# A change to a kernel

A Trainium2 kernel in raw Bass. Each change is traced through the code before it is run; then its result is given, and at the end why.

## The inputs

From the reference program:

~~~python
D_MODEL = 1024
BATCH = 1
SEQ = 128
DEPTH = 1
DEC_BATCH = 1
DEC_SEQ = 512
PAST_LEN = 128
GRID_W = 64
N_HEADS = 6
HEAD_DIM = 64
V_DIM = 2 * HEAD_DIM
ATTN_QK_WIDTH = N_HEADS * 2 * HEAD_DIM
ATTN_V_WIDTH = N_HEADS * V_DIM
N_FOURIER_GROUPS = 4
FOURIER_GROUP_DIM = 64
FOURIER_WIDTH = N_FOURIER_GROUPS * FOURIER_GROUP_DIM
IN_WIDTH = 2 * ATTN_QK_WIDTH + ATTN_V_WIDTH + FOURIER_WIDTH + 2 * D_MODEL
N_EXPERTS = 16
CAPACITY_FACTOR = 2
D_FF = 2816
ROPE_THETA = 10000.0
Q_BLOCK = 128
EPS = 1e-6
SUBLN_EPS = 1e-5
N_MOD = 6
kernel_name = 'hybrid_diffusion_diffattn_fnet_ec'
_drawn_inputs = setup_inputs
def setup_inputs(seed: int = 0) -> dict:
    key = jax.random.key(seed)
    ks = jax.random.split(key, 32)
    f32 = jnp.float32
    nrm = lambda k, shape, s: jax.random.normal(k, shape, f32) * s
    return {
        'x_prompt': nrm(ks[0], (BATCH, SEQ, D_MODEL), 1.0),
        'x_sample': nrm(ks[1], (DEC_BATCH, DEC_SEQ, D_MODEL), 1.0),
        'c': nrm(ks[2], (DEC_BATCH, D_MODEL), 1.0),
        'cache_k': nrm(ks[3], (DEC_BATCH, DEPTH, N_HEADS, PAST_LEN, 2 * HEAD_DIM), 1.0),
        'cache_v': nrm(ks[4], (DEC_BATCH, DEPTH, N_HEADS, PAST_LEN, V_DIM), 1.0),
        'c_ctx': nrm(ks[5], (D_MODEL,), 1.0),
        'w_mod': nrm(ks[6], (DEPTH, D_MODEL, N_MOD * D_MODEL), 0.5 * D_MODEL ** -0.5),
        'b_mod': nrm(ks[7], (DEPTH, N_MOD * D_MODEL), 0.02),
        'g_pre_mix': 1.0 + nrm(ks[8], (DEPTH, D_MODEL), 0.02),
        'g_post_mix': 1.0 + nrm(ks[9], (DEPTH, D_MODEL), 0.02),
        'g_pre_ffn': 1.0 + nrm(ks[10], (DEPTH, D_MODEL), 0.02),
        'g_post_ffn': 1.0 + nrm(ks[11], (DEPTH, D_MODEL), 0.02),
        'w_in': nrm(ks[12], (DEPTH, D_MODEL, IN_WIDTH), D_MODEL ** -0.5),
        'lam_q1': nrm(ks[13], (DEPTH, HEAD_DIM), 0.1),
        'lam_k1': nrm(ks[14], (DEPTH, HEAD_DIM), 0.1),
        'lam_q2': nrm(ks[15], (DEPTH, HEAD_DIM), 0.1),
        'lam_k2': nrm(ks[16], (DEPTH, HEAD_DIM), 0.1),
        'g_subln': 1.0 + nrm(ks[17], (DEPTH, V_DIM), 0.02),
        'w_proj_attn': nrm(ks[18], (DEPTH, ATTN_V_WIDTH, D_MODEL), ATTN_V_WIDTH ** -0.5),
        'w_proj_fourier': nrm(ks[19], (DEPTH, FOURIER_WIDTH, D_MODEL), FOURIER_WIDTH ** -0.5),
        'w_out': nrm(ks[20], (DEPTH, D_MODEL, D_MODEL), D_MODEL ** -0.5),
        'w_router': nrm(ks[21], (DEPTH, D_MODEL, N_EXPERTS), D_MODEL ** -0.5),
        'w_gate': nrm(ks[22], (DEPTH, N_EXPERTS, D_MODEL, D_FF), D_MODEL ** -0.5),
        'w_up': nrm(ks[23], (DEPTH, N_EXPERTS, D_MODEL, D_FF), D_MODEL ** -0.5),
        'w_down': nrm(ks[24], (DEPTH, N_EXPERTS, D_FF, D_MODEL), D_FF ** -0.5),
    }
def setup_inputs(seed=0):
    import zlib
    import numpy as np
    out = dict(_drawn_inputs(seed))
    spreads = {}
    factors = {'g_post_ffn': 8.0, 'lam_k1': 2.902, 'lam_k2': 2.874, 'g_subln': 3.295}
    for name, (base, spread) in spreads.items():
        noise = np.random.default_rng([zlib.crc32(name.encode()), seed]).standard_normal(out[name].shape)
        drawn = base * np.exp(spread * noise) if base else spread * noise
        out[name] = __import__('jax').numpy.asarray(drawn.astype(out[name].dtype))
    for name, factor in factors.items():
        out[name] = (out[name] * factor).astype(out[name].dtype)
    return out
~~~

## The kernel

This version passes the check below. Parts that the changes do not touch are left out, as marked.

~~~python
from contextlib import ExitStack
import math
import numpy as np
import concourse.bass as bass
from concourse import mybir
F32 = mybir.dt.float32
F32R = mybir.dt.float32r
U32 = mybir.dt.uint32
I32 = mybir.dt.int32
ALU = mybir.AluOpType
ACT = mybir.ActivationFunctionType
AXX = mybir.AxisListType.X
P = 128
D = 1024
KD = D // P
LAT = 512
CTX = 128
TOK = LAT + CTX
NT = TOK // P
NL = LAT // P
# ... lines 21 to 27 left out
E_ = 16
# ... lines 29 to 33 left out
CL = 2 * LAT // E_
CC = 2 * CTX // E_
CT = CL + CC
NMOD = 6
# ... lines 38 to 42 left out
RS = 18
CP = 96
# ... lines 45 to 106 left out
def program(nc, a, o):
    w_mod, w_in, w_out = a["w_mod_blocks"], a["w_in_blocks"], a["w_out"][0]
    w_gu, w_gu_rest, w_dn = a["w_gu"], a["w_gu_rest"], a["w_dn"]
    y_prompt, y_sample, new_k, new_v = o
    with ExitStack() as ctx:
        def at(name, off, shape, dt=F32):
            return nc.alloc_sbuf_tensor_at(name, shape, dt, offset=SB0 + off)
# ... lines 114 to 120 stand in the diff
        RING = 135168
        E0 = RING + NT * D * 4
        ring = [at(f"ring{i}", i * 8192 if i < 16 else E0 + 26624 + (i - 16) * 8192, [P, 2048]) for i in range(RS)]
        x1 = at("x1", RING, [P, NT, D])
        zero = at("zero", 98304, [P, D])
        qT = at("qT", 0, [P, H, TOK])
# ... lines 127 to 144 left out
        aT = at("aT", E0, [P, 5, LAT])
        w_pf = [at(f"w_pf{i}", E0 + 10240 + i * 1024, [P, 2, P]) for i in range(2)]
        gq = [at(f"gq{i}", E0 + 12288 + i * 4096, [P, KD, P]) for i in range(3)]
        gq_lo = [at(f"gq_lo{i}", E0 + 12288 + i * 4096, [P, KD, P], F32R) for i in range(3)]
# ... lines 149 to 160 stand in the diff
        assert Z0 + 65536 - 16384 <= 16 * 8192
        fin = at("fin", Z0, [P, NT, D])
        ggrow2 = at("ggrow2", Z0 + 24576, [P, 2, D])
        zfA, zfB = at("zfA", Z0 + 32768, [P, 512]), at("zfB", Z0 + 34816, [64, 512])
        zxA, zxB = at("zxA", Z0 + 36864, [P, 512]), at("zxB", Z0 + 38912, [64, 512])
        zgA, zgB = at("zgA", Z0 + 40960, [P, 512]), at("zgB", Z0 + 43008, [64, 512])
        f_dump = at("f_dump", Z0 + 45056, [P, D])
# ... lines 168 to 175 left out
        wo_sb = at("wo_sb", E0, [P, KD, D])
        M0 = E0 + 32768
        mT = at("mT", M0, [P, KD, TOK])
        wo_hi, wo_lo = at("wo_hi", 0, [P, KD, D], F32R), at("wo_lo", E0, [P, KD, D], F32R)
        mT_hi, mT_lo = at("mT_hi", 72704, [P, KD, TOK], F32R), at("mT_lo", M0, [P, KD, TOK], F32R)
        pr = [at(f"pr{i}", 126976 + i * 2560, [P, TOK]) for i in range(3)] + [at("pr3", 121856, [P, TOK])]
        negm = at("negm", 125952, [P, 2 * NITEM])
# ... lines 183 to 189 stand in the diff
        hid = at("hid", E0 + 14336, [P, 3, 256])
        hidT = [at(f"hidT{i}", E0 + 17408 + i * 3072, [P, 3, GW[i]]) for i in range(NGRP)]
        yb = at("yb", E0 + 43008, [64, 512])
        ggT = at("ggT", E0 + 45056, [2 * KD, P])
        ssz, ssw, rsz = (at(n, E0 + 45568 + 32 * i, [P, 2]) for i, n in enumerate(("ssz", "ssw", "rsz")))
        idx_oB = [at(f"idx_oB{n}", E0 + 46400 + 32 * n, [CC, 1], I32) for n in range(2)]
        fA, fB = at("fA", E0 + 50176, [E_, P]), at("fB", E0 + 50688, [E_, 2, CC])
# ... lines 197 to 203 left out
        topi = at("topi", E0 + 49472, [E_, CT], U32)
        topf = at("topf", E0 + 49792, [E_, CT])
        S0 = [E0 + 53248]
        def small(name, shape, dt=F32):
            off = S0[0]
            S0[0] += (int(np.prod(shape[1:])) * 4 + 31) // 32 * 32
            return at(name, off, shape, dt)
        par = small("par", [P, 225])
        ident, pT = par[:, 0:P], par[:, P:P + 97]
        w_r = small("w_r", [P, KD, E_])
        modT = small("modT", [P, NMOD * KD, 2])
        A1, A2 = small("A1", [P, 2, KD]), small("A2", [P, 2, KD])
        GG1, GG2 = small("GG1", [P, 2, KD]), small("GG2", [P, 2, KD])
        mhalf, one = small("mhalf", [P, 1]), small("one", [P, 1])
        gsub = small("gsub", [P, 1])
        ssx, rsx = small("ssx", [P, NT]), small("rsx", [P, NT])
        ssy, rsy = small("ssy", [P, NT]), small("rsy", [P, NT])
        ss2, rs2 = small("ss2", [P, NT]), small("rs2", [P, NT])
        lsum, lexp, nlam = small("lsum", [P, 2]), small("lexp", [P, 2]), small("nlam", [P, 1])
# ... lines 223 to 230 stand in the diff
        ld_par, ld_tab, ld_cache, ld_dft, ld_wr, ld_wo = (
            sem(n) for n in ("ld_par", "ld_tab", "ld_cache", "ld_dft", "ld_wr", "ld_wo"))
        ld_x = [sem(f"ld_x{t}") for t in range(NT)]
        ld_slab = [sem(f"ld_slab{i}") for i in range(3)]
# ... lines 235 to 247 left out
        mod_done, mod1_ready, mod2_ready = sem("mod_done"), sem("mod1_ready"), sem("mod2_ready")
# ... lines 249 to 253 left out
        s_done, negm_ready, p_ready, a_ready = sem("s_done"), sem("negm_ready"), sem("p_ready"), sem("a_ready")
        aT_done, aT_ev, pv_done, o_taken, ss_done, ss_taken, o_rstd, rT_done, oT_ev = (
            sem(n) for n in ("aT_done", "aT_ev", "pv_done", "o_taken", "ss_done", "ss_taken", "o_rstd", "rT_done", "oT_ev"))
        gate_done, sig_done, pf_ev, pa_done, mg_ev = (
# ... lines 258 to 270 stand in the diff
        mixer_gone, router_gone = sem("mixer_gone"), sem("router_gone")
        w_ld = [sem(f"w_ld{i}") for i in range(RS)]
# ... lines 273 to 280 stand in the diff
            sem(n) for n in ("rows_got", "z_ready", "out_rows"))
        z_sum = sem("z_sum")
        x_rs, y_rs, x1_rs, f_rs = (sem(n) for n in ("x_rs", "y_rs", "x1_rs", "f_rs"))
        p_chain = sem("p_chain")
        v_chain = sem("v_chain")
        x_mul, x_add = sem("x_mul"), sem("x_add")
        N_M1 = 4
        INP = [FW] + 6 * [HALF]
# ... lines 289 to 357 left out
        LATE = list(range(NL)) + [NL]
        def home(t):
            return t if t == NL else NL - 1 - t
        def cond(t):
            return 1 if t == NL else 0
# ... lines 363 to 367 left out
        def val(e, per, c):
            return e[0] * per + (e[1] * per + c)
        def number(e):
            return e[0] + e[1]
        def is_first(e):
            return isinstance(e[0], int) and number(e) == 0
        def is_last(e):
            return isinstance(e[0], int) and number(e) == E_ - 1
# ... lines 376 to 390 left out
        def after(e):
            return (e[0], e[1] + 1)
# ... lines 393 to 405 left out
        def _(sp):
            sp.dma_start(par[:, :], a["small"]).then_inc(ld_par, 16)
            for t in TILES:
                src = a["x_prompt"][0] if t == NL else a["x_sample"][0, t * P:(t + 1) * P]
                sp.dma_start(x1[:, home(t), :], src).then_inc(ld_x[t], 16)
            def load_slab(kind, i):
                dst = slab_of(kind, i)
# ... lines 413 to 422 left out
                else:
# ... lines 424 to 427 left out
                    n, c0 = INP[i], KD * sum(INP[:i])
# ... lines 429 to 471 left out
            for t in LATE:
                src = a["x_prompt"][0] if t == NL else a["x_sample"][0, t * P:(t + 1) * P]
# ... lines 474 to 478 left out
            for n, (kind, e, G, k) in enumerate(FLOW_W):
# ... lines 480 to 483 left out
                dst = ring[n % RS]
# ... lines 485 to 491 left out
            for t in range(NT):
                sp.wait_ge(w_used, FREE + t // 2)
                src = ysum_dram[2 * t * P:2 * (t + 1) * P, :].rearrange("(p n) d -> p (n d)", n=2)
# ... lines 495 to 505 left out
            for t in range(NT):
                sp.wait_ge(f_ready, t + 1)
                dst = y_prompt[0] if t == NL else y_sample[0, t * P:(t + 1) * P]
                sp.dma_start(dst, fin[:, t, :]).then_inc(out_stored, 16)
# ... lines 510 to 514 left out
        def _(pool):
            steps = [0]
            def link(ins):
                steps[0] += 1
                ins.then_inc(p_chain, 1)
                pool.wait_ge(p_chain, steps[0])
# ... lines 521 to 524 left out
            pool.memset(one[:, :], 1.0).then_inc(zero_set, 1)
# ... lines 526 to 528 left out
            for i, t in enumerate(TILES):
                pool.wait_ge(x_sq, i + 1)
                rstd(rsx[:, t:t + 1], ssx[:, t:t + 1], D, EPS).then_inc(x_rs, 1)
            pool.wait_ge(mrow_done, N_M1)
            for t in range(NT):
                dst = ysum_dram[2 * t * P:2 * (t + 1) * P, :].rearrange("(p n) d -> p (n d)", n=2)
                pool.dma_start(dst, zero[:, :]).then_inc(scattered, 16)
# ... lines 536 to 543 left out
            for g in range(NG):
                pool.wait_ge(ss_taken, g + 1)
                n = len(GROUPS[g])
                pool.tensor_tensor(o_rs[:, g, 0:n], o_rs[:, g, 0:n], mhalf[:, :].to_broadcast([P, n]),
                                   ALU.pow).then_inc(o_rstd, 1)
            for i, t in enumerate(LATE):
                pool.wait_ge(y_sq, i + 1)
# ... lines 551 to 588 stand in the diff
                pool.sem_inc(pool_turn, 1)
                pool.tensor_copy(idx_sA[:, :], idxA[:, bass.ds(e, 1)]).then_inc(idxs_set, 1)
                for n in range(2):
                    pool.tensor_copy(idx_sB[n][:, :], idxB[:, n, bass.ds(e, 1)]).then_inc(idxs_set, 1)
                pool.wait_ge(idxs_set, e * 3 + 3)
                pool.sem_inc(pool_turn, 1)
                pool.wait_ge(yr_ready, e * 2 + 2)
                pool.sem_inc(pool_turn, 1)
                scatter()
            for e in (E_ - 2, E_ - 1):
# ... lines 599 to 603 left out
                if e == E_ - 2:
                    pool.wait_ge(yr_ready, 2 * e + 2)
# ... lines 606 to 609 left out
            def rows_of(src, zA, zB):
                for idx, rows in ((idx_sA[:, :], zA[:, :]), (idx_sB[0][:, :], zB[0:CC, :]), (idx_sB[1][:, :], zB[32:32 + CC, :])):
                    pool.indirect_dma_start(rows, None, src[:, :],
                                            bass.IndirectOffsetOnAxis(ap=idx, axis=0)).then_inc(rows_got, 16)
# ... lines 614 to 616 left out
            for t in range(NT):
                pool.wait_ge(f_sq, t + 1)
                rstd(rsx[:, t:t + 1], ssx[:, t:t + 1], D, EPS).then_inc(f_rs, 1)
# ... lines 620 to 635 left out
        def _(pe):
            def mm(out, lhsT, rhs, first, last, **kw):
                return pe.matmul(out, lhsT, rhs, start=first, stop=last, **kw)
# ... lines 639 to 702 left out
            def transposes(j):
# ... lines 704 to 709 left out
                src = zr[j % 3][:, :]
# ... lines 711 to 713 left out
            for u, (kind, n, half, t) in enumerate(UNITS):
# ... lines 715 to 722 left out
                for k in range(KD):
                    hi, lo = hT_hi[:, k, t * P:(t + 1) * P], hT_lo[:, k, t * P:(t + 1) * P]
# ... lines 725 to 749 left out
            for c in range(2):
                for i in range(2 * NL):
                    t, part = divmod(i, 2)
# ... lines 753 to 855 left out
            for m in range(KD):
                if m >= 2:
                    pe.wait_ge(mg_ev, m - 1)
# ... lines 859 to 861 left out
                for k in range(H):
                    last = mm(ps[:, 2 + m % 2, 0:P], w_pa[m][:, k, :], oT[:, k, LAT:TOK], k == 0, k == H - 1)
                last.then_inc(pa_done, 1)
                if m == 0:
                    for n in range(6 * KD - 3, 6 * KD):
                        half_taken(pe, n)
                    for c in range(2):
                        for k in range(KD):
# ... lines 870 to 915 stand in the diff
                pe.wait_ge(aff_ready, i + 1)
                if t == NL:
                    pe.wait_ge(affT_used, 1)
# ... lines 919 to 945 stand in the diff
            pe.transpose(ps[:, 6, 2 * E_:3 * E_], vA[:, :], par[0:E_, 0:E_])
            pe.transpose(ps[0:64, 6, 3 * E_:4 * E_], vB[:, :], par[0:E_, 0:E_]).then_inc(tabT_done, 1)
            pe.wait_ge(tab_set, 1)
# ... lines 949 to 951 left out
            def gate_up(e, G):
                n = 2 * GW[G]
                for k in range(KD):
                    if k == 0 and G == 0:
                        pe.wait_ge(x_add, val(e, 2, 2))
                    if k == 0 and not (is_first(e) and G == 0):
                        pe.wait_ge(hid_ready, val(e, NGRP, G))
# ... lines 959 to 964 left out
            def down(e, G):
                pe.wait_ge(hidT_ready, val(e, NGRP, G + 1))
                if G == 0 and not is_first(e):
                    pe.wait_ge(yr_ready, val(e, 2, 0))
                for c in range(0, GD[G], 2):
                    first, last_ = G == 0 and c == 0, G == 2 and c == GD[G] - 2
                    w = arrived(("d", number(e), G, c))
                    for i in range(2):
                        for x in range(4):
                            h0 = i * D + x // 2 * 512
                            mm(ps[32 * x:32 * x + 32, 3, :], hidT[G][:, x % 2, 32 * (c + i):32 * (c + i) + 32], w[:, h0:h0 + 512],
                               first and i == 0, last_ and i == 1)
                    for x in range(4):
# ... lines 978 to 991 stand in the diff
                    down(before(e), 2)
                gate_up(e, 1)
# ... lines 994 to 1000 stand in the diff
        @block.scalar
        def _(act):
            act.wait_ge(ld_par, 16)
# ... lines 1004 to 1006 left out
            for t in TILES:
                act.wait_ge(ld_x[t], 16)
                act.activation(xn[:, t, :], x1[:, home(t), :], ACT.Square, accum_out=ssx[:, t:t + 1]).then_inc(x_sq, 1)
            def mod_copy(i):
# ... lines 1011 to 1014 left out
                act.activation(mrow[:, :], ps[:, 6 + i % 2, :], ACT.Copy).then_inc(mrow_ready, 1)
# ... lines 1016 to 1018 left out
            for k in range(1, KD, 2):
                act.wait_ge(xT_lat, k + 1)
                act.activation(hT[:, k, 0:LAT], ps[:, k % 4, :], ACT.Identity, bias=modT[:, SH1 + k, 0:1],
                               scale=A1[:, 0, k:k + 1]).then_inc(h_odd, 1)
            act.wait_ge(xT_ctx, 1)
            for k in range(4, KD):
                last = act.activation(hT[:, k, LAT:TOK], ps[:, 4 + k // 4, (k % 4) * P:(k % 4 + 1) * P], ACT.Identity,
                                      bias=modT[:, SH1 + k, 1:2], scale=A1[:, 1, k:k + 1])
            last.then_inc(h_odd, 1)
            def in_high(n, piece):
# ... lines 1029 to 1034 left out
                act.activation(in_hi[n % 2][:, k:k + 2, :], in_slab[n % 2][:, k:k + 2, :], ACT.Copy).then_inc(in_hi_ready, 1)
            act.wait_ge(h_even, KD // 2)
            act.wait_ge(h_odd, KD // 2)
            for t in range(NT):
# ... lines 1039 to 1041 left out
                act.activation(hT_hi[:, :, t * P:(t + 1) * P], hT[:, :, t * P:(t + 1) * P], ACT.Copy).then_inc(hh_ready, 1)
# ... lines 1043 to 1054 left out
            for u, (kind, n, half, t) in enumerate(UNITS):
                if kind == "f" or kind == "v" or t == NL:
                    act.wait_ge(z_done, u + 1)
                if kind == "f":
                    c0, c1 = (0, LAT) if t < NL else (LAT, TOK)
# ... lines 1060 to 1112 left out
            def o_take(g):
# ... lines 1114 to 1119 left out
                act.activation(o_sb[:, 0:w], ps[:, 4, 0:w], ACT.Copy).then_inc(o_taken, 1)
            def half_tanh(n):
# ... lines 1122 to 1126 left out
                if r >= 2 and m >= 1:
                    act.wait_ge(pf_ev, 2 * m - 1 + x)
                buf = t_a[:, m, :] if r < 2 else t_f[:, :]
                act.activation(buf[:, x * HT:(x + 1) * HT], ps[:, 5 + n % 3, 0:HT], ACT.Tanh, scale=0.5).then_inc(sig_done, 1)
# ... lines 1131 to 1149 left out
            for b in range(4):
                act.activation(ggrow[:, b // 2, (b % 2) * 512:(b % 2 + 1) * 512], ps[:, 4 + b, :], ACT.Copy).then_inc(gg_ev, 1)
            def merged_high(m):
                act.wait_ge(mg_ev, m + 1)
                act.wait_ge(gate_done, 6 * KD)
                act.activation(mT_hi[:, m, :], mT[:, m, :], ACT.Copy).then_inc(m_hi, 1)
            def out_high(k):
                act.wait_ge(ld_wo, 16)
                act.activation(wo_hi[:, k, :], wo_sb[:, k, :], ACT.Copy).then_inc(wo_hi_ready, 1)
            for m in range(KD):
                merged_high(m)
                if 2 <= m < 6:
                    out_high(2 * m - 4)
# ... lines 1163 to 1171 stand in the diff
            def x1_square(i):
# ... lines 1173 to 1207 stand in the diff
                    act.wait_ge(hid_ready, val(e, NGRP, G))
                act.activation(sil[:, :, 0:GW[G]], ps[:, 0:3, 0:GW[G]], ACT.Silu).then_inc(sil_ready, 1)
            def result_out(e):
                act.wait_ge(w_used, used_up("d", e, 2))
                act.wait_ge(scattered, val(e, 48, 16 * NT))
                act.activation(yrA[:, :], ps[:, 3, :], ACT.Copy, scale=gA[:, bass.ds(number(e), 1)]).then_inc(yr_ready, 1)
                act.activation(yrB[0:64, :], ps[0:64, 4, :], ACT.Copy,
                               scale=gB[:, bass.ds(number(e), 1)]).then_inc(yb_low, 1)
# ... lines 1216 to 1241 left out
            act.activation(yb[:, :], ps[64:128, 4, :], ACT.Copy).then_inc(yb_low, 1)
# ... lines 1243 to 1248 left out
        def _(dve):
            steps = [0]
            def link(ins):
                steps[0] += 1
                ins.then_inc(v_chain, 1)
                dve.wait_ge(v_chain, steps[0])
# ... lines 1255 to 1375 left out
            def mean_square(g):
                n = len(GROUPS[g])
                dve.wait_ge(ss_done, g + 1)
                dve.tensor_scalar(o_rs[:, g, 0:n], ps[:, 4, 0:n], 1.0 / (2 * DH), SUB_EPS, ALU.mult,
                                  ALU.add).then_inc(ss_taken, 1)
            def normed(g):
# ... lines 1382 to 1384 left out
                if t == NL:
                    out = oT[:, h:h + n, LAT:TOK]
                    dve.scalar_tensor_tensor(out, o_sb[:, 0:n * P].rearrange("p (j q) -> p j q", j=n), gsub[:, 0:1],
                                             ps[:, 4, 0:n * P].rearrange("p (j q) -> p j q", j=n), ALU.mult,
                                             ALU.mult).then_inc(oT_ev, 1)
                else:
                    dve.scalar_tensor_tensor(oT[:, h, 0:LAT], o_sb[:, :], gsub[:, 0:1], ps[:, 4, :], ALU.mult,
                                             ALU.mult).then_inc(oT_ev, 1)
            def fourier_gated(n):
# ... lines 1394 to 1400 left out
                dve.scalar_tensor_tensor(mT[:, m, tok], t_f[:, tok], 1.0, ps[:, 5 + n % 3, 0:HT], ALU.add,
                                         ALU.mult).then_inc(pf_ev, 1)
            for i in range(SLOTS):
# ... lines 1404 to 1417 left out
                    for s in splits(i - 1):
                        gate_low(s, 1)
                for n in halves_done(i, 1):
# ... lines 1421 to 1426 stand in the diff
            def out_low(k):
                dve.wait_ge(wo_hi_ready, k + 1)
                dve.tensor_tensor(wo_lo[:, k, :], wo_sb[:, k, :], wo_hi[:, k, :].bitcast(F32),
                                  ALU.subtract).then_inc(wo_lo_ready, 1)
            dve.wait_ge(sig_done, 4 * KD)
            for m in range(KD):
                dve.wait_ge(pa_done, m + 1)
                gate = t_a[:, m, :]
                if m >= 1:
                    dve.wait_ge(mg_ev, m)
# ... lines 1437 to 1439 left out
                dve.tensor_tensor(mT[:, m, :], mT[:, m, :], t_pa[:, :], ALU.add).then_inc(mg_ev, 1)
# ... lines 1441 to 1446 left out
            def residual(i):
                t = LATE[i]
                b = 2 * (i % 2)
                if i == 0:
                    dve.wait_ge(gg_ev, 4)
                dve.wait_ge(ld_x[t], 32)
                dve.wait_ge(y_rs, i + 1)
                dve.scalar_tensor_tensor(row[i % 2][:, :], ps[:, b:b + 2, :].rearrange("p b n -> p (b n)"),
# ... lines 1455 to 1476 stand in the diff
                dve.tensor_scalar(aff[i % 2][:, :], aff[i % 2][:, :], lrec[:, i:i + 1], None,
                                  ALU.mult).then_inc(aff_ready, 1)
            def choose(work, n, c0, r, more):
                v8, i8 = topv[:, c0 + 8 * r:c0 + 8 * r + 8], topi[:, c0 + 8 * r:c0 + 8 * r + 8]
                link(dve.max(v8, work[:, 0:n]))
# ... lines 1482 to 1497 stand in the diff
            dve.tensor_copy(work[:, :], ps[0:E_, 7, :]).then_inc(affT_used, 1)
# ... lines 1499 to 1521 stand in the diff
                dve.tensor_scalar(fB[:, n, :], topf[:, CL:CT], 2.0, float(n), ALU.mult, ALU.add)
                dve.tensor_copy(vA[:, n * CL:(n + 1) * CL], topv[:, 0:CL])
# ... lines 1524 to 1553 stand in the diff
                if G > 0 or not is_first(e):
                    dve.wait_ge(hidT_ready, val(e, NGRP, G))
                n = GW[G]
                dve.tensor_tensor(hid[:, :, 0:n], sil[:, :, 0:n], ps[:, 0:3, n:2 * n], ALU.mult).then_inc(hid_ready, 1)
            def turned(e, G):
                dve.wait_ge(hid_ready, val(e, NGRP, G + 1))
                dve.transpose(hidT[G][:, :, :], hid[:, :, 0:GW[G]]).then_inc(hidT_ready, 1)
            def result_sum(e):
                dve.wait_ge(w_used, used_up("d", e, 2))
                dve.tensor_copy(yb[:, :], ps[64:128, 4, :]).then_inc(yb_high, 1)
                dve.wait_ge(yb_high, val(e, 1, 1))
                dve.wait_ge(yb_low, val(e, 1, 1))
                dve.scalar_tensor_tensor(yrB[0:64, :], yb[:, :], gB[:, bass.ds(number(e), 1)], yrB[0:64, :],
                                         ALU.mult, ALU.add).then_inc(yr_ready, 1)
# ... lines 1568 to 1584 left out
            def finish(t):
# ... lines 1586 to 1589 left out
                dve.tensor_tensor(fin[:, t, :], fin[:, t, :], x1[:, home(t), :], ALU.add).then_inc(f_ready, 1)
# ... lines 1591 to 1660 left out
~~~

## The check

Each version is built for the chip and then run in the instruction-level simulator with its race detector on. The run must end, and the outputs must be finite and agree with the reference within bounds. A version can fail by a data race, a semaphore race, a deadlock, NaN or inf, wrong values, a read of memory that it has not written, or a refusal by the build. The simulator fills memory that was never written with NaN and refuses most reads of bytes that still belong to an earlier tile.

## Change 1, to the kernel above

~~~diff
--- before.py
+++ after.py
@@ -114,7 +114,7 @@
         def sem(name):
             return ctx.enter_context(nc.semaphore(name))
         ps = ctx.enter_context(nc.psum_tensor("ps", [P, 8, 512], F32))
-        xn_dram = nc.dram_tensor("xn_dram", [TOK, D], F32)
+        xn_dram = nc.dram_tensor("xn_dram", [4 * TOK, 256], F32)
         ysum_dram = nc.dram_tensor("ysum_dram", [2 * TOK, 512], F32)
         x1_dram = nc.dram_tensor("x1_dram", [2 * TOK, 512], F32)
         gg_dram = nc.dram_tensor("gg_dram", [2 * KD, P], F32)
@@ -149,12 +149,16 @@
         gq_hi = [at(f"gq_hi{i}", o_, [P, KD, P], F32R) for i, o_ in enumerate((E0 + 24576, E0 + 28672, E0 + 48128, 0))]
         t_f = at("t_f", 113664, [P, TOK])
         t_a = at("t_a", 93184, [P, KD, TOK])
+        w_g, w_s = (at(n, 113664 + 1024 * i, [P, 2, KD, E_]) for i, n in enumerate(("w_g", "w_s")))
+        s_part, s_row = (at(n, 115712 + 128 * i, [P, 2, E_]) for i, n in enumerate(("s_part", "s_row")))
+        lg = [at(f"lg{i}", 115968 + 64 * i, [P, E_]) for i in range(2)]
         o_sb, o_sq = at("o_sb", 117760, [P, LAT]), at("o_sq", 119808, [P, LAT])
         t_pa = at("t_pa", 117760, [P, TOK])
         o_rs = at("o_rs", 124416, [P, NG, 4])
         B0 = 110592
         ggrow = at("ggrow", 33792, [P, 2, D])
         row = [at(f"row{i}", B0 + 8192 + i * 4096, [P, D]) for i in range(2)]
+        xq = [at(f"xq{i}", 98304 + i * 4096, [P, D]) for i in range(2)]
         h2T = [at(f"h2T{i}", B0 + 16384 + i * 4096, [P, KD, P]) for i in range(2)]
         FREE = (NF // 2 + KD * NGRP) * E_ - RS + 1
         Z0 = (FREE - 1) % RS * 8192
@@ -183,7 +187,9 @@
         psumr = at("psumr", 126208, [P, 2 * NITEM])
         rs = at("rs", 126464, [P, 2 * NITEM])
         nl = at("nl", 126720, [P, NITEM])
-        xe = at("xe", E0, [CT, D])
+        xe = at("xe", E0, [P, 3, 256])
+        xs = at("xs", E0 + 47104, [P, 3, 256])
+        fG = at("fG", E0 + 11264, [E_, 3, 4, 32])
         yrA, yrB = at("yrA", E0 + 4096, [P, 512]), at("yrB", E0 + 6144, [P, 512])
         xeT = at("xeT", E0 + 8192, [P, KD, CP])
         sil = at("sil", E0 + 11264, [P, 3, 256])
@@ -223,8 +229,8 @@
         lneg, lden, lrec = small("lneg", [P, NT]), small("lden", [P, NT]), small("lrec", [P, NT])
         aff = [small(f"aff{i}", [P, E_]) for i in range(2)]
         work_c = small("work_c", [E_, CTX])
-        idxT = small("idxT", [CT, E_], I32)
-        idx_g = small("idx_g", [CT, 1], I32)
+        idxT = small("idxT", [P, 3, E_], I32)
+        idx_g = [small(f"idx_g{g}", [P, 1], I32) for g in range(3)]
         assert SB0 + S0[0] <= 229344, S0[0]
         G_PRE_MIX, G_POST_MIX, G_PRE_FFN, G_POST_FFN, C_COL = 48, 56, 64, 72, 80
         SH1, SC1, GT1, SH2, SC2, GT2 = (KD * i for i in range(NMOD))
@@ -258,13 +264,15 @@
             sem(n) for n in ("gate_done", "sig_done", "pf_ev", "pa_done", "mg_ev"))
         gg_done, gg_ev = sem("gg_done"), sem("gg_ev")
         m_hi, m_lo, wo_hi_ready, wo_lo_ready = (sem(n) for n in ("m_hi", "m_lo", "wo_hi_ready", "wo_lo_ready"))
-        y_done, y_sq, y_used, x1_ready, x1_sq, x2_ready, x2_T = (
-            sem(n) for n in ("y_done", "y_sq", "y_used", "x1_ready", "x1_sq", "x2_ready", "x2_T"))
+        y_done, y_sq, y_used, x1_ready, x1_sq, x1_T = (
+            sem(n) for n in ("y_done", "y_sq", "y_used", "x1_ready", "x1_sq", "x1_T"))
         h2_a, h2_v, lg_done, lneg_ready, lexp_ready, aff_ready, affT_done, affT_used = (
             sem(n) for n in ("h2_a", "h2_v", "lg_done", "lneg_ready", "lexp_ready", "aff_ready", "affT_done", "affT_used"))
         x2_stored = [sem(f"x2_stored{i}") for i in range(2)]
-        top_ready, topT_done, idx_ready = sem("top_ready"), sem("topT_done"), sem("idx_ready")
+        wr_ready, shift_done = sem("wr_ready"), sem("shift_done")
+        idx_ready = sem("idx_ready")
         w_used = sem("w_used")
+        xq_ready = sem("xq_ready")
         hidT_ready = sem("hidT_ready")
         tab_ready, tabT_done, tab_set = sem("tab_ready"), sem("tabT_done"), sem("tab_set")
         yb_low, yb_high = sem("yb_low"), sem("yb_high")
@@ -273,8 +281,8 @@
         idxg_set, idxs_set, gathered, scattered = (
             sem(n) for n in ("idxg_set", "idxs_set", "gathered", "scattered"))
         pool_turn = sem("pool_turn")
-        xeT_done, sil_ready, hid_ready, yr_ready = (
-            sem(n) for n in ("xeT_done", "sil_ready", "hid_ready", "yr_ready"))
+        xs_ready, sil_ready, hid_ready, yr_ready = (
+            sem(n) for n in ("xs_ready", "sil_ready", "hid_ready", "yr_ready"))
         f_sq, f_ready, out_stored = (sem(n) for n in ("f_sq", "f_ready", "out_stored"))
         x1_stored, gg_set, gg_stored, gg_loaded = (sem(n) for n in ("x1_stored", "gg_set", "gg_stored", "gg_loaded"))
         rows_got, z_ready, out_rows = (
@@ -551,38 +559,42 @@
                 rstd(rsy[:, i:i + 1], ssy[:, i:i + 1], D, EPS).then_inc(y_rs, 1)
                 pool.wait_ge(x1_sq, i + 1)
                 rstd(rs2[:, i:i + 1], ss2[:, i:i + 1], D, EPS).then_inc(x1_rs, 1)
-                pool.wait_ge(x2_ready, i + 1)
-                pool.dma_start(xn_dram[t * P:(t + 1) * P, :], row[i % 2][:, :]).then_inc(x2_stored[i % 2], 16)
+                pool.wait_ge(xq_ready, i + 1)
+                dst = xn_dram[4 * t * P:4 * (t + 1) * P, :].rearrange("(p x) d -> p (x d)", x=4)
+                pool.dma_start(dst, xq[i % 2][:, :]).then_inc(x2_stored[i % 2], 16)
                 dst = x1_dram[2 * t * P:2 * (t + 1) * P, :].rearrange("(p n) d -> p (n d)", n=2)
                 pool.dma_start(dst, x1[:, home(t), :]).then_inc(x1_stored, 16)
             pool.wait_ge(x2_stored[0], 16 * ((NT + 1) // 2))
             pool.wait_ge(x2_stored[1], 16 * (NT // 2))
             pool.wait_ge(idx_ready, 1)
             def gather():
-                pool.indirect_dma_start(xe[:, :], None, xn_dram[:, :],
-                                        bass.IndirectOffsetOnAxis(ap=idx_g[:, :], axis=0)).then_inc(gathered, 16)
+                for g in range(3):
+                    pool.indirect_dma_start(xe[:, g, :], None, xn_dram[:, :],
+                                            bass.IndirectOffsetOnAxis(ap=idx_g[g][:, :], axis=0)).then_inc(gathered, 16)
             def scatter():
                 for idx, rows in ((idx_sA[:, :], yrA[:, :]), (idx_sB[0][:, :], yrB[0:CC, :]),
                                   (idx_sB[1][:, :], yrB[32:32 + CC, :])):
                     pool.indirect_dma_start(ysum_dram[:, :], bass.IndirectOffsetOnAxis(ap=idx, axis=0), rows, None,
                                             compute_op=ALU.add).then_inc(scattered, 16)
-            pool.tensor_copy(idx_g[:, :], idxT[:, 0:1]).then_inc(idxg_set, 1)
-            pool.wait_ge(idxg_set, 1)
-            gather()
-            pool.wait_ge(gathered, 16)
+            def first_rows(e):
+                for g in range(3):
+                    pool.tensor_copy(idx_g[g][:, :], idxT[:, g, e:e + 1]).then_inc(idxg_set, 1)
+                pool.wait_ge(idxg_set, 3 * e + 3)
+                gather()
+            first_rows(0)
+            pool.wait_ge(gathered, 48)
             pool.sem_inc(router_gone, 1)
-            pool.wait_ge(xeT_done, 1)
-            pool.tensor_copy(idx_g[:, :], idxT[:, 1:2]).then_inc(idxg_set, 1)
-            pool.wait_ge(idxg_set, 2)
-            gather()
+            pool.wait_ge(xs_ready, 1)
+            first_rows(1)
             pool.wait_ge(tab_set, 1)
             pool.wait_ge(gg_set, 1)
             pool.dma_start(gg_dram[:, :], ggT[:, :]).then_inc(gg_stored, 16)
             with pool.Fori(0, E_ - 2) as e:
-                pool.wait_ge(xeT_done, e + 2)
+                pool.wait_ge(xs_ready, e + 2)
                 pool.sem_inc(pool_turn, 1)
-                pool.tensor_copy(idx_g[:, :], idxT[:, bass.ds(e + 2, 1)]).then_inc(idxg_set, 1)
-                pool.wait_ge(idxg_set, e + 3)
+                for g in range(3):
+                    pool.tensor_copy(idx_g[g][:, :], idxT[:, g, bass.ds(e + 2, 1)]).then_inc(idxg_set, 1)
+                pool.wait_ge(idxg_set, e * 3 + 9)
                 pool.sem_inc(pool_turn, 1)
                 gather()
                 pool.wait_ge(scattered, e * 48 + NT * 16)
@@ -870,46 +882,42 @@
                             last = pe.transpose(ps[:, 4 + 2 * c + k // 4, (k % 4) * P:(k % 4 + 1) * P],
                                                 GG1[:, c, k:k + 1].to_broadcast([P, P]), ident)
                     last.then_inc(gg_done, 1)
-            def out_proj(i, part):
+            def out_proj(i, s0, s1):
                 t = LATE[i]
-                if i == 0 and part == 0:
-                    pe.wait_ge(gg_ev, 4)
-                if i >= 2 and part == 0:
-                    pe.wait_ge(y_used, i - 1)
-                if i == 0 and part == 0:
-                    pe.wait_ge(mg_ev, KD)
-                for n in range(2):
-                    for k in range(KD):
-                        if (n == 1 and k >= 4) != (part == 1):
-                            continue
-                        if i == 0 and n == 0:
-                            pe.wait_ge(m_lo, k + 1)
-                            pe.wait_ge(wo_lo_ready, k + 1)
-                        out = ps[:, 2 * (i % 2) + n, :]
-                        hi, lo = mT_hi[:, k, t * P:(t + 1) * P], mT_lo[:, k, t * P:(t + 1) * P]
-                        mm(out, hi, wo_hi[:, k, n * 512:(n + 1) * 512], k == 0, False)
-                        mm(out, lo, wo_hi[:, k, n * 512:(n + 1) * 512], False, False)
-                        last = mm(out, hi, wo_lo[:, k, n * 512:(n + 1) * 512], False, k == KD - 1)
-                if part == 1:
+                if s0 == 0:
+                    if i == 0:
+                        pe.wait_ge(gg_ev, 4)
+                        pe.wait_ge(mg_ev, KD)
+                    if i >= 2:
+                        pe.wait_ge(y_used, i - 1)
+                for s in range(s0, s1):
+                    n, k = divmod(s, KD)
+                    if i == 0 and n == 0:
+                        pe.wait_ge(m_lo, k + 1)
+                        pe.wait_ge(wo_lo_ready, k + 1)
+                    out = ps[:, 2 * (i % 2) + n, :]
+                    hi, lo = mT_hi[:, k, t * P:(t + 1) * P], mT_lo[:, k, t * P:(t + 1) * P]
+                    mm(out, hi, wo_hi[:, k, n * 512:(n + 1) * 512], k == 0, False)
+                    mm(out, lo, wo_hi[:, k, n * 512:(n + 1) * 512], False, False)
+                    last = mm(out, hi, wo_lo[:, k, n * 512:(n + 1) * 512], False, k == KD - 1)
+                if s1 == 2 * KD:
                     last.then_inc(y_done, 1)
-            def x2_T_(i):
-                pe.wait_ge(x2_ready, i + 1)
+            def x1_T_(i):
+                pe.wait_ge(x1_ready, i + 1)
                 if i >= 1:
                     pe.wait_ge(h2_a, i)
                     pe.wait_ge(h2_v, i)
                 for k in range(KD):
                     last = pe.transpose(ps[:, 4 + k // 4, (k % 4) * P:(k % 4 + 1) * P],
-                                        row[i % 2][:, k * P:(k + 1) * P], ident)
-                last.then_inc(x2_T, 1)
+                                        x1[:, home(LATE[i]), k * P:(k + 1) * P], ident)
+                last.then_inc(x1_T, 1)
             def router(i):
-                if i == 0:
-                    pe.wait_ge(ld_wr, 16)
                 pe.wait_ge(h2_a, i + 1)
                 pe.wait_ge(h2_v, i + 1)
                 if i >= 1:
-                    pe.wait_ge(lexp_ready, i)
+                    pe.wait_ge(lneg_ready, i)
                 for k in range(KD):
-                    last = mm(ps[:, 6, 0:E_], h2T[i % 2][:, k, :], w_r[:, k, :], k == 0, k == KD - 1)
+                    last = mm(ps[:, 6, 0:E_], h2T[i % 2][:, k, :], w_g[:, cond(LATE[i]), k, :], k == 0, k == KD - 1)
                 last.then_inc(lg_done, 1)
             def aff_T(i):
                 t = LATE[i]
@@ -919,27 +927,31 @@
                 dst = ps[0:E_, 7, 0:P] if t == NL else ps[0:E_, 7, t * P:(t + 1) * P]
                 pe.transpose(dst, aff[i % 2][:, :], ident).then_inc(affT_done, 1)
             for i in range(NT):
-                out_proj(i, 0)
-                if i == NT - 1:
-                    x2_T_(i - 1)
-                out_proj(i, 1)
-                if 1 <= i < NT - 1:
-                    x2_T_(i - 1)
-                if i >= 2:
-                    router(i - 2)
-                if i >= 3:
-                    aff_T(i - 3)
+                out_proj(i, 0, 8)
+                if i == 0:
+                    pe.wait_ge(wr_ready, 1)
+                    mm(ps[:, 6, 64:64 + 2 * E_], one[:, :].to_broadcast([P, P]),
+                       s_part[:, :, :].rearrange("p c e -> p (c e)"), True, True).then_inc(shift_done, 1)
+                else:
+                    x1_T_(i - 1)
+                out_proj(i, 8, 10)
+                if i >= 1:
+                    router(i - 1)
+                out_proj(i, 10, 14)
+                if i >= 1:
+                    aff_T(i - 1)
+                out_proj(i, 14, 16)
             pe.sem_inc(mixer_gone, 1)
-            router(NT - 2)
-            aff_T(NT - 3)
-            aff_T(NT - 2)
-            x2_T_(NT - 1)
+            x1_T_(NT - 1)
             router(NT - 1)
             aff_T(NT - 1)
-            pe.wait_ge(top_ready, 1)
-            pe.transpose(ps[0:CT, 5, 0:E_], topf[:, :], par[0:E_, 0:E_]).then_inc(topT_done, 1)
+            pe.wait_ge(tab_ready, 1)
+            for g in range(3):
+                last = pe.transpose(ps[:, 5, g * E_:(g + 1) * E_], fG[:, g, :, :].rearrange("e x j -> e (x j)"),
+                                    par[0:E_, 0:E_])
+            last.then_inc(tabT_done, 1)
             pe.transpose(ps[0:2 * KD, 4, 0:P], GG2[:, :, :].rearrange("p c k -> p (c k)"), ident)
-            pe.wait_ge(tab_ready, 1)
+            pe.wait_ge(tab_ready, 2)
             pe.transpose(ps[:, 6, 0:E_], fA[:, :], par[0:E_, 0:E_])
             for n in range(2):
                 pe.transpose(ps[0:CC, 6, (4 + n) * E_:(5 + n) * E_], fB[:, n, :], par[0:E_, 0:E_])
@@ -978,14 +990,6 @@
                         last = mm(ps[32 * x:32 * x + 32, 4, :], hidT[G][:, 2, 32 * (c + x // 2):32 * (c + x // 2) + 32],
                                   w[:, x * 512:x * 512 + 512], first, last_)
                     last.then_inc(w_used, 1)
-                    if G == 1 and c == 0 and not is_last(e):
-                        tokens_T(after(e))
-            def tokens_T(e):
-                pe.wait_ge(gathered, val(e, 16, 16))
-                for k in range(KD):
-                    last = pe.transpose(ps[:, 6 + k // 4, (k % 4) * CT:(k % 4 + 1) * CT], xe[:, k * P:(k + 1) * P],
-                                        par[0:CT, 0:CT])
-                last.then_inc(xeT_done, 1)
             def multiply_expert(e):
                 gate_up(e, 0)
                 if not is_first(e):
@@ -994,7 +998,6 @@
                 down(e, 0)
                 gate_up(e, 2)
                 down(e, 1)
-            tokens_T((0, 0))
             for e in range(E_):
                 multiply_expert((0, e))
             down((0, E_ - 1), 2)
@@ -1163,9 +1166,6 @@
                     out_high(2 * m - 3)
             def y_square(i):
                 act.wait_ge(y_done, i + 1)
-                if i >= 2:
-                    act.wait_ge(x2_T, i - 1)
-                    act.wait_ge(x2_stored[i % 2], 16 * (i // 2))
                 b = 2 * (i % 2)
                 act.activation(row[i % 2][:, :], ps[:, b:b + 2, :].rearrange("p b n -> p (b n)"), ACT.Square, scale=0.5,
                                accum_out=ssy[:, i:i + 1]).then_inc(y_sq, 1)
@@ -1173,35 +1173,30 @@
                 act.wait_ge(x1_ready, i + 1)
                 act.activation(row[i % 2][:, :], x1[:, home(LATE[i]), :], ACT.Square,
                                accum_out=ss2[:, i:i + 1]).then_inc(x1_sq, 1)
+            def quarters(i):
+                act.wait_ge(x1_rs, i + 1)
+                if i >= 2:
+                    act.wait_ge(x2_stored[i % 2], 16 * (i // 2))
+                dst = xq[i % 2][:, :].rearrange("p (x f c) -> p f x c", x=4, f=KD)
+                src = x1[:, home(LATE[i]), :].rearrange("p (f x c) -> p f x c", f=KD, x=4)
+                act.activation(dst, src, ACT.Copy, scale=rs2[:, i:i + 1]).then_inc(xq_ready, 1)
             def h2_high(i):
-                c = cond(LATE[i])
-                act.wait_ge(x2_T, i + 1)
+                act.wait_ge(x1_T, i + 1)
                 if i >= 2:
                     act.wait_ge(lg_done, i - 1)
-                for k in range(4, KD):
-                    last = act.activation(h2T[i % 2][:, k, :], ps[:, 4 + k // 4, (k % 4) * P:(k % 4 + 1) * P],
-                                          ACT.Identity, bias=modT[:, SH2 + k, c:c + 1], scale=A2[:, c, k:k + 1])
-                last.then_inc(h2_a, 1)
+                act.activation(h2T[i % 2][:, 4:KD, :], ps[:, 5, :].rearrange("p (k t) -> p k t", k=4), ACT.Copy).then_inc(h2_a, 1)
             def l_exp(i):
                 act.wait_ge(lneg_ready, i + 1)
                 if i >= 2:
                     act.wait_ge(affT_done, i - 1)
-                act.activation(aff[i % 2][:, :], ps[:, 6, 0:E_], ACT.Exp, bias=lneg[:, i:i + 1],
+                act.activation(aff[i % 2][:, :], lg[i % 2][:, :], ACT.Exp, bias=lneg[:, i:i + 1],
                                accum_out=lden[:, i:i + 1]).then_inc(lexp_ready, 1)
-            for i in range(NT - 1):
+            for i in range(NT):
                 y_square(i)
                 x1_square(i)
-                if i >= 1:
-                    h2_high(i - 1)
-                if i >= 2:
-                    l_exp(i - 2)
-            h2_high(NT - 2)
-            y_square(NT - 1)
-            l_exp(NT - 3)
-            l_exp(NT - 2)
-            x1_square(NT - 1)
-            h2_high(NT - 1)
-            l_exp(NT - 1)
+                h2_high(i)
+                quarters(i)
+                l_exp(i)
             def silu(e, G):
                 act.wait_ge(w_used, used_up("gu", e, G))
                 if G > 0 or not is_first(e):
@@ -1421,6 +1416,18 @@
                     fourier_gated(n)
                 for n in halves_done(i, 2):
                     fourier_gated(n)
+            dve.wait_ge(ld_wr, 16)
+            dve.wait_ge(mod2_ready, 1)
+            dve.wait_ge(pf_ev, 2 * KD)
+            for c in range(2):
+                dve.tensor_tensor(w_s[:, c, :, :], w_r[:, :, :],
+                                  modT[:, SH2:SH2 + KD, c:c + 1].to_broadcast([P, KD, E_]), ALU.mult)
+                last = dve.tensor_tensor(w_g[:, c, :, :], w_r[:, :, :],
+                                         A2[:, c, :].unsqueeze(2).to_broadcast([P, KD, E_]), ALU.mult)
+            link(last)
+            for c in range(2):
+                last = dve.tensor_reduce(s_part[:, c, :], w_s[:, c, :, :].rearrange("p k e -> p e k"), AXX, ALU.add)
+            last.then_inc(wr_ready, 1)
             def merged_low(m):
                 dve.wait_ge(m_hi, m + 1)
                 dve.tensor_tensor(mT_lo[:, m, :], mT[:, m, :], mT_hi[:, m, :].bitcast(F32), ALU.subtract).then_inc(m_lo, 1)
@@ -1455,22 +1462,17 @@
                                          rsy[:, i:i + 1], ggrow[:, cond(t), :], ALU.mult, ALU.mult).then_inc(y_used, 1)
                 dve.wait_ge(y_used, i + 1)
                 dve.tensor_tensor(x1[:, home(t), :], x1[:, home(t), :], row[i % 2][:, :], ALU.add).then_inc(x1_ready, 1)
-            def scaled(i):
-                t = LATE[i]
-                dve.wait_ge(x1_rs, i + 1)
-                dve.tensor_scalar(row[i % 2][:, :], x1[:, home(t), :], rs2[:, i:i + 1], None, ALU.mult).then_inc(x2_ready, 1)
             def h2_low(i):
-                c = cond(LATE[i])
-                dve.wait_ge(x2_T, i + 1)
+                dve.wait_ge(x1_T, i + 1)
                 if i >= 2:
                     dve.wait_ge(lg_done, i - 1)
-                for k in range(4):
-                    last = dve.tensor_scalar(h2T[i % 2][:, k, :], ps[:, 4 + k // 4, (k % 4) * P:(k % 4 + 1) * P],
-                                             A2[:, c, k:k + 1], modT[:, SH2 + k, c:c + 1], ALU.mult, ALU.add)
-                last.then_inc(h2_v, 1)
+                dve.tensor_copy(h2T[i % 2][:, 0:4, :], ps[:, 4, :].rearrange("p (k t) -> p k t", k=4)).then_inc(h2_v, 1)
             def l_max(i):
+                c = cond(LATE[i])
                 dve.wait_ge(lg_done, i + 1)
-                dve.tensor_reduce(lneg[:, i:i + 1], ps[:, 6, 0:E_], AXX, ALU.max, negate=True).then_inc(lneg_ready, 1)
+                dve.wait_ge(x1_rs, i + 1)
+                link(dve.scalar_tensor_tensor(lg[i % 2][:, :], ps[:, 6, 0:E_], rs2[:, i:i + 1], s_row[:, c, :], ALU.mult, ALU.add))
+                dve.tensor_reduce(lneg[:, i:i + 1], lg[i % 2][:, :], AXX, ALU.max, negate=True).then_inc(lneg_ready, 1)
             def affinity(i):
                 dve.wait_ge(lexp_ready, i + 1)
                 link(dve.reciprocal(lrec[:, i:i + 1], lden[:, i:i + 1]))
@@ -1482,16 +1484,11 @@
                 link(dve.max_index(i8, v8, work[:, 0:n]))
                 if more:
                     link(dve.match_replace(work[:, 0:n], v8, work[:, 0:n], -1.0))
+            dve.wait_ge(shift_done, 1)
+            link(dve.tensor_copy(s_row[:, :, :], ps[:, 6, 64:64 + 2 * E_].rearrange("p (c e) -> p c e", c=2)))
             for i in range(NT - 1):
                 residual(i)
-                scaled(i)
-                if i >= 1:
-                    h2_low(i - 1)
-                if i >= 2:
-                    l_max(i - 2)
-                    affinity(i - 2)
-            h2_low(NT - 2)
-            for i in (NT - 3, NT - 2):
+                h2_low(i)
                 l_max(i)
                 affinity(i)
             dve.wait_ge(affT_done, NL)
@@ -1499,23 +1496,30 @@
             dve.wait_ge(affT_used, 1)
             for r in range(CL // 8):
                 choose(work, LAT, 0, r, r < CL // 8 - 1)
-                if r == 0:
+                if r == 1:
                     residual(NT - 1)
                 if r == 2:
-                    scaled(NT - 1)
+                    h2_low(NT - 1)
                 if r == 3:
-                    h2_low(NT - 1)
-                if r == 5:
                     l_max(NT - 1)
-                if r == 6:
+                if r == 4:
                     affinity(NT - 1)
             dve.wait_ge(affT_done, NT)
             link(dve.tensor_copy(work_c[:, :], ps[0:E_, 7, 0:P]))
             for r in range(CC // 8):
                 choose(work_c, CTX, CL, r, r < CC // 8 - 1)
+            for x in range(4):
+                dve.tensor_scalar(fG[:, 0:2, x, :], topi[:, 0:CL].rearrange("e (g j) -> e g j", g=2), 4.0, float(x),
+                                  ALU.mult, ALU.add)
+                for n in range(2):
+                    last = dve.tensor_scalar(fG[:, 2, x, CC * n:CC * (n + 1)], topi[:, CL:CT], 4.0, float(4 * LAT + x),
+                                             ALU.mult, ALU.add)
+            link(last)
+            dve.sem_inc(tab_ready, 1)
+            dve.wait_ge(tabT_done, 1)
+            dve.tensor_copy(idxT[:, :, :], ps[:, 5, 0:3 * E_].rearrange("p (g e) -> p g e", g=3)).then_inc(idx_ready, 1)
             dve.tensor_copy(topf[:, 0:CL], topi[:, 0:CL])
             link(dve.tensor_scalar(topf[:, CL:CT], topi[:, CL:CT], float(LAT), None, ALU.add))
-            dve.sem_inc(top_ready, 1)
             link(dve.memset(vB[:, :], 0.0))
             for n in range(2):
                 dve.tensor_scalar(fA[:, n * CL:(n + 1) * CL], topf[:, 0:CL], 2.0, float(n), ALU.mult, ALU.add)
@@ -1524,30 +1528,32 @@
                 last = dve.tensor_copy(vB[:, 32 * n:32 * n + CC], topv[:, CL:CT])
             link(last)
             dve.sem_inc(tab_ready, 1)
-            dve.wait_ge(topT_done, 1)
-            dve.tensor_copy(idxT[:, :], ps[0:CT, 5, 0:E_]).then_inc(idx_ready, 1)
-            dve.wait_ge(tabT_done, 1)
+            dve.wait_ge(tabT_done, 2)
             dve.tensor_copy(idxA[:, :], ps[:, 6, 0:E_])
             dve.tensor_copy(idxB[:, :, :], ps[0:CC, 6, 4 * E_:6 * E_].rearrange("p (n e) -> p n e", n=2))
             for n in range(2):
                 dve.tensor_scalar(idx_oB[n][:, :], ps[0:CC, 6, (5 + n) * E_ - 1:(5 + n) * E_], -2.0 * LAT, None, ALU.add)
             dve.tensor_copy(ggT[:, :], ps[0:2 * KD, 4, 0:P]).then_inc(gg_set, 1)
             dve.tensor_copy(gA[:, :], ps[:, 6, 2 * E_:3 * E_])
-            dve.memset(xeT[:, :, CT:CP], 0.0)
             dve.tensor_copy(gB[:, :], ps[0:64, 6, 3 * E_:4 * E_]).then_inc(tab_set, 1)
             dve.wait_ge(tab_set, 1)
             def tokens_scaled(e):
-                dve.wait_ge(xeT_done, val(e, 1, 1))
-                for c, (c0, c1) in enumerate(((0, CL), (CL, CT))):
-                    src = ps[:, 6:8, 0:4 * CT].rearrange("p b (k c) -> p b k c", k=4)[:, :, :, c0:c1]
-                    dst = xeT[:, :, c0:c1].rearrange("p (b k) c -> p b k c", b=2)
-                    gain_ = A2[:, c, :].rearrange("p (b k) -> p b k", b=2).unsqueeze(3).to_broadcast([P, 2, 4, c1 - c0])
+                dve.wait_ge(gathered, val(e, 48, 48))
+                if not is_first(e):
+                    dve.wait_ge(x_mul, val(e, 2, 0))
+                dve.transpose(xs[:, :, :].rearrange("p g d -> p (g d)"), xe[:, :, :].rearrange("p g d -> p (g d)")).then_inc(
+                    xs_ready, 1)
+                dve.wait_ge(xs_ready, val(e, 1, 1))
+                for c, (g0, g1) in enumerate(((0, 2), (2, 3))):
+                    src = xs[:, g0:g1, :].rearrange("p g (f j) -> p f g j", f=KD)
+                    dst = xeT[:, :, 32 * g0:32 * g1].rearrange("p f (g j) -> p f g j", j=32)
+                    gain_ = A2[:, c, :].unsqueeze(2).unsqueeze(3).to_broadcast([P, KD, g1 - g0, 32])
                     dve.tensor_tensor(dst, src, gain_, ALU.mult).then_inc(x_mul, 1)
             def tokens_shifted(e):
                 dve.wait_ge(x_mul, val(e, 2, 2))
-                for c, (c0, c1) in enumerate(((0, CL), (CL, CT))):
-                    dst = xeT[:, :, c0:c1]
-                    shift = modT[:, SH2:SH2 + KD, c:c + 1].to_broadcast([P, KD, c1 - c0])
+                for c, (g0, g1) in enumerate(((0, 2), (2, 3))):
+                    dst = xeT[:, :, 32 * g0:32 * g1]
+                    shift = modT[:, SH2:SH2 + KD, c:c + 1].to_broadcast([P, KD, 32 * (g1 - g0)])
                     dve.tensor_tensor(dst, dst, shift, ALU.add).then_inc(x_add, 1)
             def gated(e, G):
                 dve.wait_ge(sil_ready, val(e, NGRP, G + 1))
~~~

### Trace

1. Hunks in order.
 - xn_dram becomes [2560, 256].
 - w_g, w_s, s_part, s_row and lg go at 113664 to 116096; xq goes at 98304.
 - xe becomes [P,3,256]; xs is at E0+47104 and fG at E0+11264.
 - idxT and idx_g grow. Semaphores x1_T, wr_ready, shift_done, xq_ready and xs_ready replace x2_ready, x2_T, top_ready, topT_done and xeT_done.
 - Pool stores xq and gathers three times per expert.
 - PE splits out_proj by step, transposes x1, uses w_g, adds a ones matmul in bank 6 and drops tokens_T.
 - Scalar writes xq and copies bank 5.
 - Vector builds w_g and s_row, copies bank 4, forms lg and fG, and transposes xe into xs.

2. Is the router algebra kept? The old logit is (x·rs·A2 + shift)·w_r. The new one is `ps[:, 6, 0:E_]` (x against A2·w_r) times rs2 plus s_row. s_part sums shift·w_r over k. With `one` broadcast as lhsT, the matmul sums over partitions into every row. Equal up to rounding; only a near tie in the top-k could move.

3. Token layout. xq element x*256+f*32+c holds x1[f*128+x*32+c]. DRAM row 4*token+x is that quarter. fG[g,x,j] = 4*topi+x, flattened to partition 32x+j, and context adds 4*512+x, which matches t=4 starting at row 2048. The 32×32 block transpose sends xe[32x+j, g, 32f+c] to xs[32x+c, g, 32f+j], so partition 32x+c is feature 128f+32x+c, as A2 and modT expect. Group 2 holds the 16 context tokens twice, so all 96 columns are written and the removed memset is not missed. Only rows 0:16 and 32:48 of yrB are scattered, so the duplicates reach no output.

4. Gather counts. first_rows(0) waits for idxg_set 3, first_rows(1) for 6, and the loop at e=0 waits for 9, at e=13 for 48. Vector waits for gathered 48, 96, ..., 768. Set e+1 is issued only after xs_ready e+1, which follows the full count of set e, so a later DMA cannot fill an earlier count. The same wait protects xe and idx_g from overwriting. xs is protected by `x_mul, val(e, 2, 0)`.

5. Does removing tokens_T lose the order between PE reading xeT and Vector overwriting it? The old xeT_done came after gate_up(e,2) on PE. The new tokens_scaled waits only on gathered, x_mul and xs_ready. If it follows gated(e,2), sil_ready already implies w_used of that gate_up. Its call site is in lines 1568 to 1584, left out, so this stays open.

6. PE, first trip: out_proj(0,0,8) waits for gg_ev 4 and mg_ev 8. The ones matmul waits for wr_ready, which Vector raises before the merge loop, so mg_ev forms no cycle. Bank 6 was last read by the ggrow copies, already awaited. Its start flag clears bits of bank 6 only, and no group is open there.

7. Second trip: x1_T_(0) needs x1_ready 1, from y_done 1, y_sq, y_rs and residual(0). router(0) needs h2_a 1 and h2_v 1. l_max(0) needs lg_done 1 and x1_rs 1; l_exp(0) follows quarters(0), which needs only x1_rs 1. aff_T(0) then has aff_ready 1. No cycle appears.

8. Last trip, i=4: x1_T_(3), router(3) and aff_T(3) precede out_proj(4,14,16). Vector passes affT_done 4, then residual(4) at r=1 waits for y_rs 5, which follows y_done 5 without needing Vector. x1_T_(4), h2_low at r=2, router(4), l_max at r=3 and affinity at r=4 follow. affT_used 1 is raised before these.

9. aff_T(3) now comes before the last two out_proj steps, so the top-k may write while PE reads mT_lo. At steps 14 and 15 PE reads k=6 and 7 of the context tile: M0+17408..17920 = E0+50176..50688, and E0+52736..53248. topi is E0+49472..49792 and topf ends at 50112. fA at 50176 is written only after affT_done 5. The printed tables miss those bytes. work and topv stand in left-out lines.

10. PSUM hazards. Router(i) rewrites bank 6 after lneg_ready i, and the link on lg makes the bank read complete before that. Scalar no longer reads bank 6. Banks 4 and 5 are rewritten after h2_a and h2_v. The three index transposes in bank 5 follow router(4), hence h2_a 5. tabT_done 1 and 2 match the two increments, as tab_ready does.

11. SBUF hazards. w_g to lg lie inside t_f (113664..116224). The wait `pf_ev, 2 * KD` ends all its readers, and those follow its writers. xq lies in t_a, whose readers end by mg_ev 8, before y_done 1. xq reuse waits 16, 16, 32 for i=2, 3, 4, each per parity. row no longer feeds a DMA or PE, so its dropped waits guard nothing. Between y_square and x1_square, y_rs and x1_ready order the two engines. lg[i%2] is reused after lexp_ready i-1.

12. xs covers topi and topf. Their last readers are earlier Vector instructions, and tabT_done 2 is awaited before tokens_scaled. fG under sil is read by PE before idx_ready, hence before any silu. xe ends at E0+3072, clear of yrA.

13. Ring slots. xq is exactly slot 12, and w_g spans 113664..114688 in slot 13. quarters(4) and router(4) come after `pe.sem_inc(mixer_gone, 1)`. Old row and h2T needed router_gone only from slot 14 on. Whether slots 12 and 13 wait for router_gone is in lines 480 to 491, left out. router_gone itself follows gathered 48, which is late enough. xq beginning exactly at 12*8192 fits a guard from slot 12, but does not prove it.

14. Small space: from 208896, the allocations sum as 928+512+384+256+64+32+192+96+96+128+512+192+96 = 3488, ending at 212384. The limit leaves 16960 bytes for SB0, whose value is not printed; growth is 192 bytes.

15. Operands: Scalar's Copy with a per-partition scale is the form result_out uses. PSUM inputs are single per Vector instruction, and the w_g products are SBUF with broadcasts. Pool touches no PSUM. The inserted waits on ld_wr and mod2_ready replace PE's ld_wr wait; the increment of mod2_ready is left out.

16. Weighing: no fault is certain on the printed lines. The riskiest new access is xq and w_g living past mixer_gone in slots 12 and 13; after that comes the xeT overwrite without tokens_T. Inside the router, `pf_ev, 2 * KD` and the x2_stored waits close the new buffers' reuse. Forecast: a pass, with a race over a ring slot as the chief alternative.

Verdict before the run: it passes the check (chance of passing: 73 in 100).

### Result

The version passed the check. It also gave the right result on a Trainium2 chip.

## Why change 1 passed

A near version failed with a data race:

~~~text
RaceCondition: Single-core race (core 0)
WRITE(w_s_116) without proper synchronization with prior op READ(t_f_113) which is DVE instruction #387, but this WRITE is only synchronized with DVE instructions through #385.
Prior Instruction I-13920 : DVE TensorScalarPtr wait:S[gate_done]>=47 out=[dt.float32@mT_156_set+4480:[[5120, 128], [1, 320]]] in=[dt.float32@t_f_113_set:[[640, 128], [1, 320]], 1, dt.float32@ps_set+3072:[[4096, 128], [1, 320]]] op0=AluOpType.add reverse0=False op1=AluOpType.mult reverse1=False apply_transpose=False is_tensor_scalar_addr=False is_scalar_tensor_tensor=True is_tensor_tensor_scan=False negate_second_output=False  update:S[pf_ev]++1
[cut]
~~~

From that version to this one:

~~~diff
--- before.py
+++ after.py
@@ -1419,4 +1419,5 @@
             dve.wait_ge(ld_wr, 16)
             dve.wait_ge(mod2_ready, 1)
+            dve.wait_ge(pf_ev, 2 * KD)
             for c in range(2):
                 dve.tensor_tensor(w_s[:, c, :, :], w_r[:, :, :],
~~~

The easiest break is the new use of `t_f`'s bytes. `t_f` spans 113664..116224. `w_g` takes 113664..114688 and `w_s` 114688..115712, with `s_part`, `s_row` and `lg` after them up to 116096. `fourier_gated` reads `t_f` on Vector until its last `pf_ev` increment, and the `w_s` product comes right after that loop on the same engine.

The near version lacks only `dve.wait_ge(pf_ev, 2 * KD)`. Its message names exactly this pair: the read `[1, 320]` of `t_f` covers 113664..114944, and the first `w_s` product writes 114688..115200, so 256 bytes per partition are shared. The mT offset 4480 is 7*640, so the read is the first half of m = 7, whose increment is the 15th of 16. Waiting for 16 covers both halves of every m.

The rule comes from the message: program order on Vector does not satisfy the checker, which wants a semaphore covering DVE instruction #387 and finds one only through #385. The Trainium skill ("VectorE: DVE Perf Modes") measures stale data for a same-engine read after write. It states nothing for this write after read, so harm from the near version on a chip is unproven, and no chip run of it is shown.

The trace in hindsight. The forecast was right. Step 11 decided it: it placed `w_g` to `lg` inside `t_f` and closed the reuse with `pf_ev, 2 * KD`, the very line the near version lacks. Steps 5 and 13 rested on left-out lines: the call site of `tokens_scaled`, and whether ring slots 12 and 13 wait for `router_gone`. The pass shows no race was found in either place, though not which line guards them. Step 9 left `work` and `topv` open, step 14 the value of SB0, and step 15 the increment of `mod2_ready`; the build and the run settle these as well.

To carry over. When new buffers are laid over an older one that the same Vector queue has just been reading, compare the byte ranges and require a wait that covers the last of the old readers (here the full count of `pf_ev`), or an explicit drain, before the first new write.
